# A change to a kernel

A Trainium2 kernel in Tile. Each change is traced through the code before it is run; then its result is given, and at the end why.

## The inputs

From the reference program:

~~~python
D_MODEL = 2048
BATCH = 1
SEQ = 256
DEPTH = 1
HEAD_DIM = 64
ATTN_WIDTH = D_MODEL // 2
N_Q_HEADS = ATTN_WIDTH // HEAD_DIM
N_KV_HEADS = N_Q_HEADS // 4
GQA_GROUP = N_Q_HEADS // N_KV_HEADS
N_BRANCH = 3
CMP_LEN = 32
CMP_STRIDE = 16
CMP_OVERLAP = CMP_LEN // CMP_STRIDE
SLC_LEN = 64
SLC_TOPK = 16
WINDOW = 512
Q_BLOCK = 64
CONV_CHANNELS = D_MODEL - ATTN_WIDTH
CONV_TAPS = 31
D_MIX = ATTN_WIDTH + CONV_CHANNELS
D_FF = ((8 * D_MODEL // 3 + 255) // 256) * 256
FFN_CONV_TAPS = 3
N_BUCKETS = 32
MAX_DISTANCE = 128
NORM_EPS = 1e-6
NEG_INF = -1e30
Q_COLS = ATTN_WIDTH
KV_COLS = N_BRANCH * 2 * N_KV_HEADS * HEAD_DIM
GATE_COLS = N_BRANCH * N_Q_HEADS
CONV_IN_COLS = 2 * CONV_CHANNELS
IN_COLS = Q_COLS + KV_COLS + GATE_COLS + CONV_IN_COLS
CHUNK = 64
Q_BLOCK_2 = 128
EPS = 1e-6
NEG_INF_2 = -1e30
MLA_HEADS = 16
MLA_Q_RANK = 768
MLA_KV_RANK = 512
MLA_NOPE = 128
MLA_ROPE = 64
MLA_V = 128
MLA_QK = MLA_NOPE + MLA_ROPE
ROPE_THETA = 10000.0
DIFF_HEADS = 8
def setup_inputs(seed=0):
    out = dict(first_inputs(seed))
    for name, value in second_inputs(seed + 1).items():
        if name != "x":
            out[name + "_2"] = value
    return out
def setup_inputs(seed=0):
    import zlib
    import numpy as np
    out = dict(_drawn_inputs(seed))
    spreads = {}
    factors = {'mix_norm_g': 3.949,
     'conv_b': 4.287,
     'conv_ln_g': 4.081,
     'conv_ln_b': 8.0,
     'ffn_norm_g': 3.248,
     'ffn_conv_b': 6.289,
     'attn_norm_g_2': 3.416,
     'b_gate_2': 21.687,
     'q_norm_g_2': 8.0,
     'kv_norm_g_2': 8.0,
     'lambda_k2_2': 4.734,
     'diff_norm_g_2': 24.047,
     'ffn_norm_g_2': 11.922,
     'final_norm_g_2': 21.855}
    for name, (base, spread) in spreads.items():
        noise = np.random.default_rng([zlib.crc32(name.encode()), seed]).standard_normal(out[name].shape)
        drawn = base * np.exp(spread * noise) if base else spread * noise
        out[name] = __import__('jax').numpy.asarray(drawn.astype(out[name].dtype))
    for name, factor in factors.items():
        out[name] = (out[name] * factor).astype(out[name].dtype)
    return out
~~~

## The kernel

This version passes the check below. Parts that the changes do not touch are left out, as marked.

~~~python
import math
from collections import deque
import numpy as np
import concourse.bass as bass
import concourse.tile as tile
from concourse import mybir
from concourse.masks import make_identity
F32 = mybir.dt.float32
F32R = mybir.dt.float32r
AF = mybir.ActivationFunctionType
ALU = mybir.AluOpType
AX = mybir.AxisListType
PSUM = bass.MemoryType.PSUM
DRAM = bass.MemoryType.DRAM
P = 128
T = 256
D = 2048
KT = D // P
DFF = 5632
FT = DFF // P
NG = 4
EPS = 1e-6
BIG = 3.0e38
NU = 65
AHEAD = 3
NRAW = 4
# ... lines 27 to 54 left out
class Pipe:
    def __init__(self):
        self.q = deque()
        self.later = []
    def push(self, *stages):
        self.q.append(stages)
    def busy(self):
        return bool(self.q) or any(self.later)
    def step(self):
        now = self.later.pop(0) if self.later else []
        if self.q:
# ... lines 66 to 68 left out
            for k, f in enumerate(unit[1:]):
                while len(self.later) <= k:
                    self.later.append([])
                if f:
                    self.later[k].append(f)
        for f in now:
            f()
    def drain(self):
        while self.busy():
            self.step()
class Acts:
    def __init__(self, pipe):
        self.d = {}
        self.pipe = pipe if callable(pipe) else lambda kt: pipe
    def get(self, kt):
        while kt not in self.d:
            assert self.pipe(kt).busy()
            self.pipe(kt).step()
        return self.d[kt]
    def put(self, kt, hi, lo):
        self.d[kt] = (hi, lo)
def body(tc, A, out, stop=None, dbg=None):
    nc = tc.nc
    pools = []
    def pool(**kw):
        cm = tc.tile_pool(**kw)
        p_ = cm.__enter__()
        pools.append(cm)
        return p_
    keep = pool(name="keep", bufs=1)
    big = pool(name="big", bufs=1)
    strm = pool(name="strm", bufs=4)
    sml = pool(name="sml", bufs=32)
    psA = pool(name="psA", bufs=4, space=PSUM)
    psB = pool(name="psB", bufs=3, space=PSUM)
    psO = pool(name="psO", bufs=1, space=PSUM)
    dram = pool(name="dram", bufs=1, space=DRAM)
    act, dve, pe, pool_e = nc.scalar, nc.vector, nc.tensor, nc.gpsimd
    cnt = [0]
    def nm(s):
        cnt[0] += 1
        return f"{s}{cnt[0]}"
    def U(s="u", dt=F32):
        return big.tile([P, 512], dt, name=nm(s), tag="U", bufs=NU)
    def two(t):
        return t.rearrange("p (a b) -> p a b", a=2)
    def small(s="s"):
        return sml.tile([P, 16], F32, name=nm(s), tag="sm")
    def bank(s="bg"):
        return psB.tile([P, 512], F32, name=nm(s), tag="bg")
    def mm(o, l, r, start=False, stop=False):
        pe.matmul(o, l, r, start=start, stop=stop, skip_group_check=True)
    items = []
    class Item:
        __slots__ = ("loads", "n", "mm", "post", "before", "raw", "hi", "lo", "pre")
    def add(loads, n, mmf, post=None, before=None, pre=None):
        it = Item()
        it.loads, it.n, it.mm, it.post, it.before, it.pre = loads, n, mmf, post, before, pre
        items.append(it)
    def wsrc(w, k0, nk, c0, n):
        return w[k0 * P:(k0 + nk) * P, c0:c0 + n].rearrange("(k p) c -> p k c", p=P)
    def whole(src, nk, n):
        return [(lambda raw: raw[:, :nk * n].rearrange("p (k c) -> p k c", k=nk), src)]
    def xst(acc, x, hi, lo, n, first, last):
        xh, xl = x
        for t in range(2):
            o = acc[t][:, :n]
            l1, l2 = xh[:, t * P:(t + 1) * P], xl[:, t * P:(t + 1) * P]
            mm(o, l1, hi, start=first)
            mm(o, l1, lo)
            mm(o, l2, hi, stop=last)
    def group(w, c0, n, kts, X, post, nk=2, before=None):
        st = {}
        nch = len(kts) // nk
        def mk(j):
            def f(hi, lo):
                if j == 0:
                    st["acc"] = [psA.tile([P, 512], F32, name=nm("acc"), tag="acc")
                                 for _ in range(2)]
                h3 = hi[:, :nk * n].rearrange("p (k c) -> p k c", k=nk)
                l3 = lo[:, :nk * n].rearrange("p (k c) -> p k c", k=nk)
                for kk in range(nk):
                    xst(st["acc"], X.get(kts[j * nk + kk]), h3[:, kk], l3[:, kk], n,
                        j == 0 and kk == 0, j == nch - 1 and kk == nk - 1)
            return f
        for j in range(nch):
            ld = whole(wsrc(w, kts[j * nk], nk, c0, n), nk, n)
            add(ld, nk * n, mk(j), post=(lambda: post(st["acc"])) if j == nch - 1 else None,
                before=before if j == 0 else None)
    pipes = []
    def pump():
        for p_, rate in list(pipes):
            r = rate() if callable(rate) else rate
            for _ in range(r):
                if p_.busy():
                    p_.step()
    state = {"loaded": 0, "split": 0}
    def load_upto(m):
        while state["loaded"] < min(m, len(items)):
            it = items[state["loaded"]]
            if it.pre:
                it.pre()
            it.raw = strm.tile([P, 1024], F32, name=nm("raw"), tag="raw", bufs=NRAW)
            for dst, src in it.loads:
                nc.sync.dma_start(dst(it.raw), src)
            state["loaded"] += 1
    def split_upto(m):
        while state["split"] < min(m, len(items)):
            it = items[state["split"]]
            load_upto(state["split"] + 1)
            it.hi = strm.tile([P, 1024], F32R, name=nm("hi"), tag="hi", bufs=AHEAD + 1)
            it.lo = strm.tile([P, 1024], F32R, name=nm("lo"), tag="lo", bufs=AHEAD + 1)
            n = it.n
            act.copy(it.hi[:, :n], it.raw[:, :n])
            dve.tensor_tensor(it.lo[:, :n], it.raw[:, :n], it.hi[:, :n].bitcast(F32),
                              op=ALU.subtract)
            state["split"] += 1
            it.raw = None
            load_upto(state["split"] + NRAW)
    def run_items(a, b):
        for i in range(a, b):
            it = items[i]
            split_upto(i + 1 + AHEAD)
            if it.before:
                it.before()
            it.mm(it.hi, it.lo)
            it.hi = it.lo = None
            pump()
            if it.post:
                it.post()
    ident = keep.tile([P, P], F32, name="ident")
    make_identity(nc, ident)
    avg = keep.tile([P, P], F32, name="avg")
    pool_e.memset(avg, 1.0 / 1024)
    late = keep.tile([P, 1], F32, name="late")
    gates = keep.tile([P, 2, 48], F32, name="gates")
    kc = keep.tile([P, 4, 16], F32, name="kc")
    nlam = keep.tile([P, 1], F32, name="nlam")
    dg8 = keep.tile([P, 2], F32, name="dg8")
    rstd = keep.tile([P, 2], F32, name="rstd")
    rsq = keep.tile([P, 2], F32, name="rsq")
    rs1 = keep.tile([P, 2], F32, name="rs1")
    xs = [keep.tile([P, D], F32, name=f"xs{t}") for t in range(2)]
    cols = keep.tile([P, 736], F32, name="cols")
    rows = [
        [("mix_norm_g", 0, 16)],
        [("attn_norm_g_2", 0, 16), ("ffn_norm_g", 0, 16), ("ffn_norm_g_2", 0, 16),
         ("q_norm_g_2", 0, 6), ("kv_norm_g_2", 0, 4), ("diff_norm_g_2", 0, 2),
         ("cmp_pos", 0, 32), ("conv_b", 0, 8), ("conv_ln_g", 0, 8), ("conv_ln_b", 0, 8)],
        [("conv_w", 0, 128)],
        [("conv_w", 128, 120)],
        [("ffn_conv_w", 0, 128)],
        [("ffn_conv_w", 128, 128)],
        [("ffn_conv_w", 256, 8), ("ffn_conv_b", 0, 88)],
    ]
    offs, first_col = {}, []
    o_ = 0
    for blk in rows:
        first_col.append(o_)
        for name, r0, n in blk:
            offs.setdefault(name, o_)
            o_ += n
    def col(name, i):
        c = offs[name] + i
        return cols[:, c:c + 1]
    def load_rows(bi, eng):
        v = U("rows")
        o = 0
        for name, r0, n in rows[bi]:
            a = A[name]
            eng.dma_start(v[o:o + n, :P], bass.AP(tensor=a.tensor, offset=a.offset + r0 * P,
                                                  ap=[[P, n], [1, P]]))
            o += n
        return bi, v, o
    def turn_rows(bi, v, n):
        b = bank("rowsT")
        pe.transpose(b[:, :n], v[:n, :P], ident[:n, :n])
        act.copy(cols[:, first_col[bi]:first_col[bi] + n], b[:, :n])
    def bcast_row(eng, dst, a, o, n):
        eng.dma_start(dst, bass.AP(tensor=a.tensor, offset=a.offset + o, ap=[[0, P], [1, n]]))
    def w2d(name):
        a = A[name]
        return a[0] if len(a.shape) == 3 else a
    urgent = Pipe()
    pipes.append((urgent, 1))
    def newton_rstd(r, v, n):
        s = small("sq")
        act.sqrt(s[:, :n], v)
        dve.reciprocal(r, s[:, :n])
        t = small("nt")
        dve.tensor_tensor(t[:, :n], r, r, op=ALU.mult)
        dve.tensor_tensor(t[:, :n], t[:, :n], v, op=ALU.mult)
        dve.tensor_scalar(t[:, :n], t[:, :n], -0.5, 1.5, op0=ALU.mult, op1=ALU.add)
        dve.tensor_tensor(r, r, t[:, :n], op=ALU.mult)
    def mean_sq(ss, ng, n):
        v = small("ms")
        dve.tensor_reduce(v[:, :2], ss[:, :2 * ng].rearrange("p (t g) -> p t g", t=2),
                          axis=AX.X, op=ALU.add)
        dve.tensor_scalar(v[:, :2], v[:, :2], 1.0 / n, EPS, op0=ALU.mult, op1=ALU.add)
        return v
    def turn4(src, c0, c1=None):
        b = bank("tr")
        for kk, c in enumerate((c0, c0 + P if c1 is None else c1)):
            for t in range(2):
                pe.transpose(b[:, kk * T + t * P: kk * T + (t + 1) * P], src[t][:, c:c + P],
                             ident)
        return b
    def turn_split(X, kt, src, c0, gain=None):
        b = turn4(src, c0)
        hi, lo = U("xh", F32R), U("xl", F32R)
        h, l = two(hi), two(lo)
        if gain is None:
            act.copy(hi, b)
            dve.tensor_tensor(lo, b, hi.bitcast(F32), op=ALU.subtract)
        else:
            for kk in range(2):
                act.activation(h[:, kk], two(b)[:, kk], AF.Copy, scale=gain(kt + kk))
            for kk in range(2):
                dve.scalar_tensor_tensor(l[:, kk], two(b)[:, kk], gain(kt + kk),
                                         h[:, kk].bitcast(F32), op0=ALU.mult, op1=ALU.subtract)
        for kk in range(2):
            X.put(kt + kk, h[:, kk], l[:, kk])
    def turn_plain(dst, src, c0, c1=None):
        act.copy(dst, turn4(src, c0, c1))
    def split_into(X, kt, f32tile):
        hi, lo = U("sh", F32R), U("sl", F32R)
        act.copy(hi, f32tile)
        dve.tensor_tensor(lo, f32tile, hi.bitcast(F32), op=ALU.subtract)
        for kk in range(2):
            X.put(kt + kk, two(hi)[:, kk], two(lo)[:, kk])
    def take(acc, scale, s="e", n=512):
        res = []
        for t in range(2):
            u = U(s)
            act.activation(u[:, :n], acc[t][:, :n], AF.Copy, scale=scale[:, t:t + 1])
            res.append(u)
        return res
    def square_sum(src, n, acc):
        j = U("junk")
        act.activation(j[:, :n], src, AF.Square, accum_out=acc)
    def xsl(t, n):
        return xs[t][:, n * 512:(n + 1) * 512]
    def residual(n, ss):
        def post(acc):
            for t in range(2):
                dve.tensor_tensor(xsl(t, n), acc[t], xsl(t, n), op=ALU.add)
            if ss is not None:
                for t in range(2):
                    square_sum(xsl(t, n), 512, ss[:, t * NG + n:t * NG + n + 1])
        return post
    def turn_group(X, n, gain):
        for j in range(2):
            urgent.push(lambda j=j: turn_split(X, 4 * n + 2 * j, xs, n * 512 + j * T, gain))
    def finish_norm(ss):
        v = mean_sq(ss, NG, D)
        newton_rstd(rstd, v[:, :2], 2)
    def boundary(n, ss, X, gain):
        r = residual(n, ss)
        def post(acc):
            r(acc)
            turn_group(X, n, gain)
            if n == NG - 1:
                finish_norm(ss)
        return post
    x_in = A["x"][0]
    xT = Acts(urgent)
    ss1 = small("ss1")
    allk = list(range(KT))
    def load_x(n):
        for t in range(2):
            nc.sync.dma_start(xsl(t, n), x_in[t * P:(t + 1) * P, n * 512:(n + 1) * 512])
    def start_piece(n):
        for j in range(2):
            turn_split(xT, 4 * n + 2 * j, xs, n * 512 + j * T, lambda kt: col("mix_norm_g", kt))
        for t in range(2):
            square_sum(xsl(t, n), 512, ss1[:, t * NG + n:t * NG + n + 1])
    v0 = load_rows(0, act)
    load_x(0)
    turn_rows(*v0)
    vs = [load_rows(bi, pool_e) for bi in (1, 2, 3)]
    pool_e.dma_start(late, A["c_late"])
    start_piece(0)
    w_in = w2d("w_in")
    sigs, us, ys = {}, {}, {}
    conv, attn = Pipe(), Pipe()
    mixT = Acts(lambda kt: conv if kt >= 8 else attn)
    def conv_gate(acc):
        for t in range(2):
            s = sigs[t] = U("sig")
            act.activation(s, acc[t], AF.Sigmoid, scale=rstd[:, t:t + 1])
    def conv_a(j):
        def post(acc):
            uu = []
            for t in range(2):
                u = U("ut")
                dve.scalar_tensor_tensor(u, acc[t], rstd[:, t:t + 1], sigs.pop(t), op0=ALU.mult,
                                         op1=ALU.mult)
                uu.append(u)
            for b in range(2):
                def f(b=b):
                    q = 2 * j + b
                    us[q], ys[q] = U("u"), U("y")
                    turn_plain(us[q], uu, b * T)
                    for k in range(30, -1, -1):
                        conv.push(lambda k=k: conv_tap(q, k))
                    if q == 3:
                        conv_norm()
                urgent.push(f)
        return post
    def conv_tap(q, k):
        u2, y2 = two(us[q]), two(ys[q])
        for kk in range(2):
            f = 2 * q + kk
            w = col("conv_w", k * 8 + f)
            if k == 30:
                act.activation(y2[:, kk], u2[:, kk], AF.Identity, scale=w, bias=col("conv_b", f))
            else:
                s = 30 - k
                dve.scalar_tensor_tensor(y2[:, kk, s:], u2[:, kk, :T - s], w, y2[:, kk, s:],
                                         op0=ALU.mult, op1=ALU.add)
    def conv_norm():
        st = {}
        def mean():
            b = st["m"] = bank("mean")
            for f in range(8):
                mm(b[:, :T], avg, two(ys[f // 2])[:, f % 2], start=f == 0, stop=f == 7)
        def center():
            mb = st.pop("m")[:, :T].unsqueeze(1).broadcast_to([P, 2, T])
            for q in range(4):
                dve.tensor_tensor(two(ys[q]), two(ys[q]), mb, op=ALU.subtract)
                s = st[q] = U("sqc")
                act.activation(s, ys[q], AF.Square)
        def var():
            b = st["v"] = bank("var")
            for f in range(8):
                mm(b[:, :T], avg, two(st[f // 2])[:, f % 2], start=f == 0, stop=f == 7)
        def rs():
            b = st.pop("v")
            v, s = U("v"), U("sd")
            r, t = v[:, T:], s[:, T:]
            dve.tensor_scalar(v[:, :T], b[:, :T], EPS, None, op0=ALU.add)
            act.sqrt(s[:, :T], v[:, :T])
            dve.reciprocal(r, s[:, :T])
            dve.tensor_tensor(t, r, r, op=ALU.mult)
            dve.tensor_tensor(t, t, v[:, :T], op=ALU.mult)
            dve.tensor_scalar(t, t, -0.5, 1.5, op0=ALU.mult, op1=ALU.add)
            dve.tensor_tensor(r, r, t, op=ALU.mult)
            st["r"] = r
        def scale(q):
            rb = st["r"].unsqueeze(1).broadcast_to([P, 2, T])
            y = ys[q]
            dve.tensor_tensor(two(y), two(y), rb, op=ALU.mult)
            for kk in range(2):
                f = 2 * q + kk
                act.activation(two(y)[:, kk], two(y)[:, kk], AF.Silu,
                               scale=col("conv_ln_g", f), bias=col("conv_ln_b", f))
        for f in (mean, center, None, var, rs, None):
            conv.push(f)
        for q in range(4):
            conv.push(lambda q=q: scale(q), lambda q=q: split_into(mixT, 8 + 2 * q, ys[q]))
    kd, V = {}, {}
    qT = {}
    def post_gates(acc):
        for t in range(2):
            act.activation(gates[:, t], acc[t][:, :48], AF.Sigmoid, scale=rstd[:, t:t + 1])
        g0 = gates[:, 0].rearrange("p (h b) -> p h b", b=3)[:, :, 0]
        dve.tensor_scalar(g0, g0, late, None, op0=ALU.mult)
        dve.tensor_scalar(rsq, rstd, 0.125, None, op0=ALU.mult)
    w1t, w2t = {}, {}
    Vc = []
    def load_cmp():
        for i in range(2):
            w1t[i] = [U("w1a"), U("w1b")]
            src = A["cmp_w1"][0, i].rearrange("(l p) c -> p l c", p=P)
            for e in range(2):
                pool_e.dma_start(w1t[i][e].rearrange("p (l c) -> p l c", l=8),
                                 src[:, e * 8:(e + 1) * 8])
            w2t[i] = U("w2")
            pool_e.dma_start(w2t[i][0:64, :64], A["cmp_w2"][0, i])
    def post_cmp(acc):
        e = take(acc, rstd)
        st = {}
        def gather(i):
            def f():
                av = two(turn4(e, i * T))
                X_ = U("cx")
                X4 = X_.rearrange("p (h t) -> p h t", h=4)
                for l in range(2):
                    for hh in range(2):
                        dst = X4[l * 64:(l + 1) * 64, hh::2, :]
                        src = av[hh * 64:(hh + 1) * 64, :, l::2]
                        act.copy(dst, src)
                XA = U("cxa")
                c = offs["cmp_pos"] + i * 16
# ... lines 463 to 470 left out
        def hidden(i):
            def f():
                b = st[("b", i)] = bank("hid")
                o = b[0:64, :60]
                for lp in range(16):
                    e_, m = divmod(lp, 8)
                    xv = st[i][e_].rearrange("p (h n b) -> p h n b", h=4, b=8)
                    w = w1t[i][e_].rearrange("p (l c) -> p l c", l=8)[:, m]
                    mm(o, w, xv[:, :, e_:e_ + 15, m], start=lp == 0, stop=lp == 15)
            return f
        def silu():
            hk_ = st["hk"] = U("hidk")
            act.activation(hk_[0:64, :60], st.pop(("b", 0))[0:64, :60], AF.Silu)
            hv = st["hv"] = U("hidv")
            pool_e.memset(hv[0:64], 0.0)
            h4 = hv.rearrange("p (h g n) -> p h g n", h=4, g=4)
            src = st.pop(("b", 1))[0:64, :60].rearrange("p (h n) -> p h n", h=4)
            for g in range(4):
                act.activation(h4[0:64, :, g, 0:15], src, AF.Silu)
        def outk():
            b = bank("kc")
            for h0 in (0, 64):
                mm(b[h0:h0 + 64, :60], w2t[0][0:64, :64], st["hk"][0:64, :60], start=True,
                   stop=True)
            act.copy(kc[:, :, :15], b[:, :60].rearrange("p (h n) -> p h n", h=4))
# ... lines 496 to 510 left out
        for f in (gather(0), gather(1), hidden(0), hidden(1), silu, None, outk, outv):
            urgent.push(f)
    def post_kv(br):
        def post(acc):
            v = V[br] = U("v")
            k = U("kt")
            for t in range(2):
                act.activation(two(k)[:, t], acc[t][:, :T], AF.Copy, scale=rstd[:, t:t + 1])
                act.activation(two(v)[:, t], acc[t][:, T:], AF.Copy, scale=rstd[:, t:t + 1])
            def f():
                b = two(turn4([two(k)[:, 0], two(k)[:, 1]], 0))
                tiles = kd[br] = [U("kd0"), U("kd1")]
                for hh in range(2):
                    h0, h1 = hh * 64, 64 - hh * 64
                    k3 = two(tiles[hh])
                    act.copy(k3[h0:h0 + 64], b[h0:h0 + 64])
                    act.copy(k3[h1:h1 + 64], b[h0:h0 + 64])
            urgent.push(f)
        return post
    gsc = dram.tile([16, P, 384], F32, name="gsc")
    Mt, grp = {}, {}
    def bias_rows():
# ... lines 533 to 536 left out
        def f():
            b = bank("g")
            mm(b[0:16, :384], r[0:32, :16], t[0:32, :384], start=True, stop=True)
            dve.tensor_tensor(m[0:16, :384], b[0:16, :384], m[0:16, :384], op=ALU.add)
            pool_e.dma_start(gsc, m[0:16, :384].unsqueeze(1).broadcast_to([16, P, 384]))
        for k in range(4):
            urgent.push(None)
        urgent.push(f)
    def load_M(hk):
        if hk > 3 or hk in Mt:
            return
        g_ = gsc[:, :, :]
        Mt[hk] = []
        for e in range(2):
            m = U("M")
            src = bass.AP(tensor=g_.tensor, offset=g_.offset + (4 * hk + 2 * e) * P * 384 + 127,
                          ap=[[383, P], [P * 384, 2], [1, T]])
            pool_e.dma_start(two(m), src)
            Mt[hk].append(m)
    def softmax_part(src, bias, dst, nmx, sums):
        dve.tensor_tensor_reduce(dst, src, bias, -1.0, BIG, op0=ALU.add, op1=ALU.min,
                                 accum_out=nmx)
        act.activation(dst, dst, AF.Exp, bias=nmx, scale=-1.0, accum_out=sums)
    def turn_probs(p_, s):
        b = bank("pt")
        pe.transpose(b[:, 0:P], p_[:, T:384], ident)
        pe.transpose(b[:, P:T], p_[:, 0:P], ident)
        pe.transpose(b[:, T:384], p_[:, P:T], ident)
        act.copy(s[:, :384], b[:, :384])
    def nsa_unit(hq, br):
# ... lines 567 to 570 left out
        def qk():
# ... lines 572 to 577 left out
            K = two(kd[br][hk % 2])[p0:p0 + 64, hk // 2]
            b = bank("s")
            mm(b[:, 0:T], q[:, P:], K, start=True, stop=True)
            mm(b[:, T:T + P], q[:, :P], K[:, :P], start=True, stop=True)
            M = two(Mt[hk][g // 2])[:, g % 2]
            pt = st["p"] = U("p")
            mx, sm = small("mx"), small("sm")
            nb = 2 - br
            j = nb - 1
            if br == 0:
                K_ = kc[p0:p0 + 64, hk]
                mm(b[:, 384:399], q[:, P:], K_[:, :15], start=True, stop=True)
                mm(b[:, 400:407], q[:, :P], K_[:, :7], start=True, stop=True)
                pc = grp[hk]["pc"][:, :T].rearrange("p (t g n) -> p t g n", t=2, g=4)
            softmax_part(b[:, 0:T], M, pt[:, 0:T], mx[:, nb + j:nb + j + 1],
                         sm[:, nb + j:nb + j + 1])
            softmax_part(b[:, T:384], M[:, P:], pt[:, T:384], mx[:, j:j + 1], sm[:, j:j + 1])
            if br == 0:
                softmax_part(b[:, 384:399], M[:, 31:T:16], pc[:, 1, g, :15], mx[:, 2:3],
                             sm[:, 2:3])
                softmax_part(b[:, 400:407], M[:, 159:T:16], pc[:, 0, g, :7], mx[:, 0:1],
                             sm[:, 0:1])
            st["sm"] = sm
            def norm():
                rg = small("rg")
                dve.reciprocal(rg[:, :2 * nb], sm[:, :2 * nb])
                r3 = rg[:, :2 * nb].rearrange("p (t b) -> p t b", t=2)
                c0 = hq * 3 + 2 * br
                dve.tensor_tensor(r3, r3, gates[:, :, c0:c0 + nb], op=ALU.mult)
                dve.tensor_scalar(pt[:, 0:T], pt[:, 0:T], rg[:, nb + j:nb + j + 1], None,
                                  op0=ALU.mult)
                dve.tensor_scalar(pt[:, T:384], pt[:, T:384], rg[:, j:j + 1], None, op0=ALU.mult)
                if br == 0:
                    dve.tensor_scalar(pc[:, 1, g, :15], pc[:, 1, g, :15], rg[:, 2:3], None,
                                      op0=ALU.mult)
                    dve.tensor_scalar(pc[:, 0, g, :7], pc[:, 0, g, :7], rg[:, 0:1], None,
                                      op0=ALU.mult)
            norm()
        def tr():
            s = st["pt"] = U("pts")
            turn_probs(st.pop("p"), s)
        def av():
            G = grp[hk]
            first = G["o"] is None
            if first:
                G["o"] = psO.tile([P, 512], F32, name=nm("o"), tag="o")
            o = two(G["o"])
            s = st.pop("pt")
            v = two(V[br])
            c = slice(g * 64, (g + 1) * 64)
            cv = slice(hk * 64, (hk + 1) * 64)
            mm(o[:, 0, c], s[:, 0:P], v[:, 0, cv], start=first)
            mm(o[:, 1, c], s[:, P:T], v[:, 0, cv])
            mm(o[:, 1, c], s[:, T:384], v[:, 1, cv])
        if not (br == 1 and g == 3):
            return [qk, tr, av]
        def av_pc():
            av()
            b = bank("pct")
            pc = grp[hk]["pc"]
            for t in range(2):
                pe.transpose(b[:, t * P:(t + 1) * P], pc[:, t * P:(t + 1) * P], ident)
            s = st["pct"] = U("pcts")
            act.copy(s[:, :T], b[:, :T])
        def pcav():
            o = two(grp[hk]["o"])
            s = st.pop("pct")
            v = two(Vc[hk // 2])[:, hk % 2]
            for t in range(2):
                mm(o[:, t], s[:, t * P:(t + 1) * P], v, stop=t == 1)
            e = st["o"] = U("oe")
            act.copy(e, grp.pop(hk)["o"])
        def otr():
            e = two(st.pop("o"))
            turn_split(mixT, 2 * hk, [e[:, 0], e[:, 1]], 0)
        return [qk, tr, av_pc, pcav, otr]
    def post_q(j):
        def post(acc):
            e = take(acc, rsq)
            for b in range(2):
                def f(b=b):
                    hk = 2 * j + b
                    qT[hk] = U("q")
                    turn_plain(qT[hk], e, b * T)
                    for hq in range(4 * hk, 4 * hk + 4):
                        for br in range(2):
                            attn.push(*nsa_unit(hq, br))
                urgent.push(f)
        return post
    for j in range(2):
        group(w_in, 3632 + j * 512, 512, allk, xT, conv_gate)
        group(w_in, 2608 + j * 512, 512, allk, xT, conv_a(j))
    for n in (1, 2, 3):
        items[2 * n].pre = lambda n=n: load_x(n)
        def bef(n=n):
            start_piece(n)
            if n == 3:
                finish_norm(ss1)
        items[2 * n - 1].before = bef
    items[8].before = lambda: [turn_rows(*v) for v in vs]
    items[10].before = bias_rows
    items[15].before = lambda: pipes.append((conv, lambda: RATE["conv"]))
    items[26].before = load_cmp
    RATE = {"conv": 2, "attn": 2}
    group(w_in, 2560, 48, allk, xT, post_gates, nk=16)
    group(w_in, 1024, 512, allk, xT, post_cmp)
    group(w_in, 1536, 512, allk, xT, post_kv(0))
    group(w_in, 2048, 512, allk, xT, post_kv(1))
    group(w_in, 0, 512, allk, xT, post_q(0),
          before=lambda: (load_M(0), pipes.append((attn, lambda: RATE["attn"]))))
    group(w_in, 512, 512, allk, xT, post_q(1))
    w_out = w2d("w_out")
    xT2 = Acts(urgent)
    ss2 = small("ss2")
    vf = []
    for n in range(NG):
        group(w_out, n * 512, 512, list(range(0, 4)), mixT, residual(n, None),
              before=(lambda: vf.extend(load_rows(bi, pool_e) for bi in (4, 5, 6)))
              if n == 0 else None)
    for n in range(NG):
        group(w_out, n * 512, 512, list(range(8, 16)), mixT, residual(n, None),
              before=(lambda: [turn_rows(*v) for v in vf]) if n == 2 else None)
    for n in range(NG):
        group(w_out, n * 512, 512, list(range(4, 8)), mixT,
              boundary(n, ss2, xT2, lambda kt: col("ffn_norm_g", kt)))
    hidT = Acts(urgent)
    sil = {}
    def taps3(src, y, f0):
        t2, y2 = two(src), two(y)
        for kk in range(2):
            f = f0 + kk
            c = lambda k: col("ffn_conv_w", k * 88 + f)
            act.activation(y2[:, kk], t2[:, kk], AF.Identity, scale=c(2),
                           bias=col("ffn_conv_b", f))
        for k, s in ((1, 1), (0, 2)):
            for kk in range(2):
                f = f0 + kk
                dve.scalar_tensor_tensor(y2[:, kk, s:], t2[:, kk, :T - s],
                                         col("ffn_conv_w", k * 88 + f), y2[:, kk, s:],
                                         op0=ALU.mult, op1=ALU.add)
    def ffn1_post(blk, gate):
        def post(acc):
            e = take(acc, rstd)
            for b in range(2):
                st = {}
                def f(b=b, st=st):
                    y = st["y"] = U("yf")
                    taps3(turn4(e, b * T), y, (44 if gate else 0) + 4 * blk + 2 * b)
                    if gate:
                        act.activation(y, y, AF.Silu)
                        sil[b] = y
                urgent.push(f)
                def g(b=b, st=st):
                    y = st["y"]
                    dve.tensor_tensor(y, y, sil.pop(b), op=ALU.mult)
                    split_into(hidT, 4 * blk + 2 * b, y)
                if not gate:
                    urgent.push(g)
        return post
    w_up = w2d("w_up")
    for blk in range(11):
        group(w_up, DFF + blk * 512, 512, allk, xT2, ffn1_post(blk, True))
        group(w_up, blk * 512, 512, allk, xT2, ffn1_post(blk, False))
    xT3 = Acts(urgent)
    ss3, ss4 = small("ss3"), small("ss4")
    w_down = w2d("w_down")
    gainb = {}
    def load_gain(name, n):
        g = gainb[n] = U("gb")
        bcast_row(nc.sync, g, A[name], n * 512, 512)
    def normed(n, ssa, ssb):
        def post(acc):
            g = gainb.pop(n)
            for t in range(2):
                dve.tensor_tensor(xsl(t, n), acc[t], xsl(t, n), op=ALU.add)
                square_sum(xsl(t, n), 512, ssa[:, t * NG + n:t * NG + n + 1])
            for t in range(2):
                dve.tensor_tensor(xsl(t, n), xsl(t, n), g, op=ALU.mult)
                if ssb is not None:
                    square_sum(xsl(t, n), 512, ssb[:, t * NG + n:t * NG + n + 1])
        return post
    def end_block1():
        v = mean_sq(ss3, NG, D)
        newton_rstd(rs1, v[:, :2], 2)
        w = small("w")
# ... lines 763 to 770 left out
        def fix(t):
            dve.tensor_scalar(xs[t], xs[t], rs1[:, t:t + 1], None, op0=ALU.mult)
        urgent.push(lambda: fix(0))
        urgent.push(lambda: fix(1))
    def down1(n):
        nr = normed(n, ss3, ss4)
        def post(acc):
            nr(acc)
            turn_group(xT3, n, lambda kt: col("attn_norm_g_2", kt))
            if n == NG - 1:
                end_block1()
        return post
    for n in range(NG):
        group(w_down, n * 512, 512, list(range(FT)), hidT, down1(n),
              before=lambda n=n: load_gain("final_norm_g", n))
    MS = 1.0 / math.sqrt(192.0)
    DS = 1.0 / math.sqrt(128.0)
# ... lines 788 to 791 left out
    mla, dif = Pipe(), Pipe()
    cqT, ckvT, ymT, ydT, mgT = Acts(urgent), Acts(urgent), Acts(mla), Acts(dif), Acts(urgent)
    B2 = {}
    def load_b2():
# ... lines 796 to 810 left out
        dve.tensor_scalar(dg8, cols[:, c:c + 2], 1.0 - LAMBDA0, None, op0=ALU.mult)
    def rope(dst, src, nh):
        cs = two(B2["cs"])[:, :, :P].rearrange("p t (k h c) -> p t k h c", k=2, h=2)
        s5 = src.rearrange("p t n (h c) -> p t n h c", h=2)
        d5 = dst.rearrange("p t n (h c) -> p t n h c", h=2)
        t_ = U("rt")
        t5 = t_[:, :4 * nh * 32].rearrange("p (t n h c) -> p t n h c", t=2, n=nh, h=2)
# ... lines 818 to 823 left out
        for t in range(2):
            dve.tensor_tensor(dst[:, t], dst[:, t],
                              t5[:, t].rearrange("p n h c -> p n (h c)"), op=ALU.add)
    def post_c(i):
        def post(acc):
            n = 320 if i == 2 else 512
            for t, c in enumerate(take(acc, rstd, "c", n)):
                craw[t][i] = c
                if i == 0:
                    square_sum(c, 512, ssq[:, 2 * t:2 * t + 1])
                elif i == 1:
                    square_sum(c[:, :T], T, ssq[:, 2 * t + 1:2 * t + 2])
                    square_sum(c[:, T:], T, sskv[:, 2 * t:2 * t + 1])
                else:
                    square_sum(c[:, :T], T, sskv[:, 2 * t + 1:2 * t + 2])
            if i == 2:
                chain()
        return post
    def chain():
# ... lines 843 to 846 left out
        def sc():
            for t in range(2):
                q, kv = r[:, t:t + 1], r[:, 2 + t:3 + t]
                for i, a, b, s in ((0, 0, 512, q), (1, 0, T, q), (1, T, 512, kv), (2, 0, T, kv)):
                    c = craw[t][i][:, a:b]
                    dve.tensor_scalar(c, c, s, None, op0=ALU.mult)
        urgent.push(sc)
        for j in range(5):
            i, c0 = divmod(j * T, 512)
            X, kt, g = (cqT, 2 * j, "q_norm_g_2") if j < 3 else (ckvT, 2 * (j - 3), "kv_norm_g_2")
            urgent.push(lambda X=X, kt=kt, g=g, i=i, c0=c0: turn_split(
                X, kt, [craw[0][i], craw[1][i]], c0, lambda k: col(g, k)))
        def kpe():
            kr = U("kr")
            src, dst = U("kp"), U("kq")
            s3 = src[:, :P].rearrange("p (t n c) -> p t n c", t=2, n=1)
            d4 = dst[:, :T].rearrange("p (t n c) -> p t n c", t=2, n=2)
            for t in range(2):
                dve.tensor_copy(s3[:, t, 0], craw[t][2][:, T:T + 64])
            rope(d4[:, :, 0:1], s3, 1)
            dve.tensor_copy(d4[:, :, 1:2], d4[:, :, 0:1])
            def g():
                b = bank("kr")
                for t in range(2):
                    pe.transpose(b[:, t * P:(t + 1) * P], dst[:, t * P:(t + 1) * P], ident)
                act.copy(kr[:, :T], b[:, :T])
                B2["kr"] = kr
            urgent.push(g)
        urgent.push(kpe)
    group(win2, 0, 512, allk, xT3, post_c(0), before=load_b2)
    group(win2, 512, 512, allk, xT3, post_c(1))
    group(win2, 1024, 320, allk, xT3, post_c(2))
    sg, bg = {}, {}
    def gate_group(br, n):
        def before():
            b = bg[(br, n)] = U("bgt")
            bcast_row(nc.sync, b, A["b_gate_2"], br * D + n * 512, 512)
        def post(acc):
            b = bg.pop((br, n))
            for t in range(2):
                s = U("sg")
                dve.scalar_tensor_tensor(s, acc[t], rstd[:, t:t + 1], b, op0=ALU.mult,
                                         op1=ALU.add)
                act.activation(s, s, AF.Sigmoid)
                sg[(br, n, t)] = s
        group(win2, 7488 + br * D + n * 512, 512, allk, xT3, post, before=before)
    gate_group(0, 0)
    pipes.append((mla, 1))
    uq, ukv = w2d("w_uq_2"), w2d("w_ukv_2")
    hp = {}
    def post_uq(p):
        def post(acc):
            h = hp[p] = {}
            e = [U("uq"), U("uq")]
            r = U("ur")
            r4 = r[:, :T].rearrange("p (t n c) -> p t n c", t=2, n=2)
            for t in range(2):
                act.activation(e[t][:, :384], acc[t][:, :384], AF.Copy, scale=MS)
            def f():
                qn = h["qn"] = U("qn")
                turn_plain(qn, e, 0, 192)
                for t in range(2):
                    src = e[t][:, :384].rearrange("p (n c) -> p n c", n=2)[:, :, P:]
                    dve.tensor_copy(r[:, T + t * P:T + (t + 1) * P].rearrange(
                        "p (n c) -> p n c", n=2), src)
                rope(r4, r[:, T:].rearrange("p (t n c) -> p t n c", t=2, n=2), 2)
            def g():
                qr = h["qr"] = U("qr")
                b = bank("qr")
                for t in range(2):
                    pe.transpose(b[:, t * P:(t + 1) * P], r[:, t * P:(t + 1) * P], ident)
                act.copy(qr[:, :T], b[:, :T])
            urgent.push(f)
            urgent.push(g)
        return post
    def post_ukv(p):
        def post(acc):
            h = hp[p]
            k, v = U("kt"), U("vm")
            h["v"] = v
            for t in range(2):
                a = two(acc[t])
                act.copy(two(k)[:, t].rearrange("p (h c) -> p h c", h=2), a[:, :, :P])
                act.copy(two(v)[:, t].rearrange("p (h c) -> p h c", h=2), a[:, :, P:])
            def f():
                kn = h["kn"] = U("kn")
                turn_plain(kn, [two(k)[:, 0], two(k)[:, 1]], 0)
                yb = {}
                for hh in range(2):
                    mla.push(*mla_head(p, hh, yb))
            urgent.push(f)
        return post
    def mla_head(p, hh, yb):
        st = {}
        p0 = hh * 64
        def qk():
            h = hp[p]
            b = bank("ms")
# ... lines 945 to 958 left out
            for t, o0, n in ((1, 0, T), (0, T, P)):
                dve.tensor_scalar(pt[:, o0:o0 + n], pt[:, o0:o0 + n], r[:, t:t + 1], None,
                                  op0=ALU.mult)
        def tr():
            s = st["pt"] = U("mpts")
            turn_probs(st.pop("p"), s)
        def av():
            s = st.pop("pt")
            v = two(hp[p]["v"])
            o = psO.tile([P, 512], F32, name=nm("mo"), tag="o")
            c = slice(hh * P, (hh + 1) * P)
            mm(o[:, :T], v[:, 0, c], s[:, :T], start=True)
            mm(o[:, P:T], v[:, 1, c], s[:, T:384], stop=True)
            if hh == 0:
                yb["h"], yb["l"] = U("ymh", F32R), U("yml", F32R)
            hi, lo = two(yb["h"])[:, hh], two(yb["l"])[:, hh]
            act.copy(hi, o[:, :T])
            dve.tensor_tensor(lo, o[:, :T], hi.bitcast(F32), op=ALU.subtract)
            ymT.put(2 * p + hh, hi, lo)
        return [qk, tr, av]
    for p in range(8):
        group(uq, p * 384, 384, list(range(6)), cqT, post_uq(p))
        group(ukv, p * 512, 512, list(range(4)), ckvT, post_ukv(p))
    for n in range(1, NG):
        gate_group(0, n)
    w_mla = w2d("w_mla_proj_2")
    mg = {}
    def post_mla(n):
        def post(acc):
            for t in range(2):
                m = mg[(n, t)] = sg.pop((0, n, t))
                dve.tensor_tensor(m, acc[t], m, op=ALU.mult)
        return post
    for n in range(NG):
        group(w_mla, n * 512, 512, allk, ymT, post_mla(n))
    pipes.append((dif, 1))
    dp = {}
    def post_dq(p, key, sc):
        def post(acc):
            e = take(acc, sc)
            h = dp.setdefault(p, {})
            h[key] = [U(key), U(key)]
            for b in range(2):
                urgent.push(lambda b=b: turn_plain(h[key][b], e, b * T))
        return post
    def post_dv(p):
        def post(acc):
            h = dp[p]
            h["dv"] = take(acc, rstd, "dv")
            h["ss"] = small("dss")
            h["o"] = [None, None]
            for hh in range(2):
                dif.push(*diff_head(p, hh))
        return post
    def diff_head(p, hh):
        st = {}
        hd = 2 * p + hh
        def qk(m):
            def f():
                h = dp[p]
# ... lines 1019 to 1043 left out
            return f
        def tr():
            s = st["pt"] = U("dpts")
            turn_probs(st.pop(0), s)
        def av():
            h = dp[p]
            s = st.pop("pt")
            v = h["dv"]
            o = psO.tile([P, 512], F32, name=nm("do"), tag="o")
            c = slice(hh * T, (hh + 1) * T)
            mm(o[:, :T], s[:, 0:P], v[0][:, c], start=True, stop=True)
            mm(o[:, T:], s[:, P:T], v[0][:, c], start=True)
            mm(o[:, T:], s[:, T:384], v[1][:, c], stop=True)
            e = h["o"][hh] = U("doe")
            act.copy(e, o)
            for t in range(2):
                square_sum(two(e)[:, t], T, h["ss"][:, 2 * hh + t:2 * hh + t + 1])
        def norm():
            h = dp[p]
            v = small("dvv")
            dve.tensor_scalar(v[:, :4], h["ss"][:, :4], 1.0 / T, EPS, op0=ALU.mult, op1=ALU.add)
            r = small("dr")
            newton_rstd(r[:, :4], v[:, :4], 4)
            for h_ in range(2):
                for t in range(2):
                    e = two(h["o"][h_])[:, t]
                    dve.tensor_scalar(e, e, r[:, 2 * h_ + t:2 * h_ + t + 1], None, op0=ALU.mult)
        def out_(h_):
            def f():
                e = two(dp[p]["o"][h_])
                turn_split(ydT, 4 * p + 2 * h_, [e[:, 0], e[:, 1]], 0,
                           lambda kt: dg8[:, kt % 2:kt % 2 + 1])
            return f
        if hh == 0:
            return [qk(0), qk(1), None, tr, None, av]
        return [qk(0), qk(1), None, tr, None, av, None, norm, None, out_(0), out_(1)]
    for p in range(4):
        group(win2, 1344 + p * 512, 512, allk, xT3, post_dq(p, "dq", rsq))
        group(win2, 3392 + p * 512, 512, allk, xT3, post_dq(p, "dk", rstd))
        group(win2, 5440 + p * 512, 512, allk, xT3, post_dv(p))
    for n in range(NG):
        gate_group(1, n)
    w_dif = w2d("w_diff_proj_2")
    def post_dif(n):
        def post(acc):
            ms = [mg.pop((n, t)) for t in range(2)]
            for t in range(2):
                s = sg.pop((1, n, t))
                dve.tensor_tensor(s, acc[t], s, op=ALU.mult)
                dve.tensor_tensor(ms[t], s, ms[t], op=ALU.add)
            for b in range(2):
                urgent.push(lambda b=b: turn_split(mgT, 4 * n + 2 * b, ms, b * T))
        return post
    for n in range(NG):
        group(w_dif, n * 512, 512, allk, ydT, post_dif(n))
    xT4 = Acts(urgent)
    ss5 = small("ss5")
    w_out2 = w2d("w_out_2")
    for n in range(NG):
        group(w_out2, n * 512, 512, allk, mgT,
              boundary(n, ss5, xT4, lambda kt: col("ffn_norm_g_2", kt)))
    hidT2 = Acts(urgent)
    w_g, w_u = w2d("w_ffn_gate_2"), w2d("w_ffn_up_2")
    def ffn2_gate(acc):
        for t in range(2):
            s = sil[t] = U("t")
            act.activation(s, acc[t], AF.Silu, scale=rstd[:, t:t + 1])
    def ffn2_up(blk):
        def post(acc):
            hs = []
            for t in range(2):
                s = sil.pop(t)
                dve.scalar_tensor_tensor(s, acc[t], rstd[:, t:t + 1], s, op0=ALU.mult,
                                         op1=ALU.mult)
                hs.append(s)
            for b in range(2):
                urgent.push(lambda b=b: turn_split(hidT2, 4 * blk + 2 * b, hs, b * T))
        return post
    for blk in range(11):
        group(w_g, blk * 512, 512, allk, xT4, ffn2_gate)
        group(w_u, blk * 512, 512, allk, xT4, ffn2_up(blk))
    ss6 = small("ss6")
    w_dn2 = w2d("w_ffn_down_2")
    o2 = out[0]
    def down2(n):
        nr = normed(n, ss6, None)
        def post(acc):
            nr(acc)
            if n == NG - 1:
                v = mean_sq(ss6, NG, D)
                newton_rstd(rstd, v[:, :2], 2)
                for k in range(NG):
                    for t in range(2):
                        r = rstd[:, t:t + 1]
                        if t == 0:
                            dve.tensor_scalar(xsl(t, k), xsl(t, k), r, None, op0=ALU.mult)
                        else:
                            act.activation(xsl(t, k), xsl(t, k), AF.Copy, scale=r)
                        (nc.sync if t == 0 else nc.scalar).dma_start(
                            o2[t * P:(t + 1) * P, k * 512:(k + 1) * 512], xsl(t, k))
        return post
    for n in range(NG):
        group(w_dn2, n * 512, 512, list(range(FT)), hidT2, down2(n),
              before=lambda n=n: load_gain("final_norm_g_2", n))
    run_items(0, len(items) if stop is None else stop)
    if dbg:
        dbg(locals())
    for cm in reversed(pools):
        cm.__exit__(None, None, None)
_INS = ["x", "rel_bias", "mix_norm_g", "w_in", "cmp_pos", "cmp_w1", "cmp_w2", "conv_w", "conv_b",
# ... lines 1154 to 1158 left out
def kernel(**inputs):
# ... lines 1160 to 1163 left out
    src = {k: np.ascontiguousarray(inputs[k]) for k in _INS}
    src.update(host_constants())
    for name, a in src.items():
        arrays[f"in_{name}"] = a
        args[name] = nc.dram_tensor(f"in_{name}", a.shape, mybir.dt.from_np(a.dtype),
                                    kind="ExternalInput").ap()
    out = nc.dram_tensor("out_0", (1, T, D), F32, kind="ExternalOutput").ap()
    with tile.TileContext(nc) as tc, tc.manual_schedule():
        body(tc, args, out)
    r = _run(nc, [arrays], core_ids=[0])
    return r.results[0]["out_0"]
~~~

## The check

Each version is built for the chip and then run in the instruction-level simulator with its race detector on. The run must end, and the outputs must be finite and agree with the reference within bounds. A version can fail by a data race, a semaphore race, a deadlock, NaN or inf, wrong values, a read of memory that it has not written, or a refusal by the build. The simulator fills memory that was never written with NaN and refuses most reads of bytes that still belong to an earlier tile. Tile gives a tile its slot at its first write; tiles of one tag take their slots in the order in which the code first writes them, while other ready work may be reordered; a deadlock over slots is found when the kernel is built.

## Change 1, to the kernel above

~~~diff
--- before.py
+++ after.py
@@ -124,6 +124,7 @@
     def add(loads, n, mmf, post=None, before=None, pre=None):
         it = Item()
         it.loads, it.n, it.mm, it.post, it.before, it.pre = loads, n, mmf, post, before, pre
+        it.raw = None
         items.append(it)
     def wsrc(w, k0, nk, c0, n):
         return w[k0 * P:(k0 + nk) * P, c0:c0 + n].rearrange("(k p) c -> p k c", p=P)
@@ -157,7 +158,7 @@
                 before=before if j == 0 else None)
     pipes = []
     def pump():
-        for p_, rate in list(pipes):
+        for p_, rate in list(reversed(pipes)):
             r = rate() if callable(rate) else rate
             for _ in range(r):
                 if p_.busy():
@@ -168,10 +169,16 @@
             it = items[state["loaded"]]
             if it.pre:
                 it.pre()
-            it.raw = strm.tile([P, 1024], F32, name=nm("raw"), tag="raw", bufs=NRAW)
+            if it.raw is None:
+                it.raw = strm.tile([P, 1024], F32, name=nm("raw"), tag="raw", bufs=NRAW)
+                for dst, src in it.loads:
+                    nc.sync.dma_start(dst(it.raw), src)
+            state["loaded"] += 1
+    def load_early(its):
+        for it in its:
+            it.raw = U("raw")
             for dst, src in it.loads:
-                nc.sync.dma_start(dst(it.raw), src)
-            state["loaded"] += 1
+                act.dma_start(dst(it.raw), src)
     def split_upto(m):
         while state["split"] < min(m, len(items)):
             it = items[state["split"]]
@@ -334,16 +341,13 @@
     xT = Acts(urgent)
     ss1 = small("ss1")
     allk = list(range(KT))
-    def load_x(n):
+    def load_x(a, n):
         for t in range(2):
-            nc.sync.dma_start(xsl(t, n), x_in[t * P:(t + 1) * P, n * 512:(n + 1) * 512])
-    def start_piece(n):
-        for j in range(2):
-            turn_split(xT, 4 * n + 2 * j, xs, n * 512 + j * T, lambda kt: col("mix_norm_g", kt))
-        for t in range(2):
-            square_sum(xsl(t, n), 512, ss1[:, t * NG + n:t * NG + n + 1])
+            nc.sync.dma_start(xs[t][:, a:a + n], x_in[t * P:(t + 1) * P, a:a + n])
+    def start_piece(j):
+        turn_split(xT, 2 * j, xs, j * T, lambda kt: col("mix_norm_g", kt))
     v0 = load_rows(0, act)
-    load_x(0)
+    load_x(0, T)
     turn_rows(*v0)
     vs = [load_rows(bi, pool_e) for bi in (1, 2, 3)]
     pool_e.dma_start(late, A["c_late"])
@@ -630,7 +634,7 @@
             mm(o[:, 1, c], s[:, P:T], v[:, 0, cv])
             mm(o[:, 1, c], s[:, T:384], v[:, 1, cv])
         if not (br == 1 and g == 3):
-            return [qk, tr, av]
+            return [qk, None, tr, None, av]
         def av_pc():
             av()
             b = bank("pct")
@@ -650,7 +654,7 @@
         def otr():
             e = two(st.pop("o"))
             turn_split(mixT, 2 * hk, [e[:, 0], e[:, 1]], 0)
-        return [qk, tr, av_pc, pcav, otr]
+        return [qk, None, tr, None, av_pc, None, pcav, None, otr]
     def post_q(j):
         def post(acc):
             e = take(acc, rsq)
@@ -667,19 +671,27 @@
     for j in range(2):
         group(w_in, 3632 + j * 512, 512, allk, xT, conv_gate)
         group(w_in, 2608 + j * 512, 512, allk, xT, conv_a(j))
+    items[1].pre = lambda: load_x(T, T)
     for n in (1, 2, 3):
-        items[2 * n].pre = lambda n=n: load_x(n)
-        def bef(n=n):
-            start_piece(n)
-            if n == 3:
-                finish_norm(ss1)
-        items[2 * n - 1].before = bef
+        items[2 * n].pre = lambda n=n: load_x(n * 512, 512)
+    for j in range(1, 8):
+        items[j - 1].before = lambda j=j: start_piece(j)
+    def start_norm(n):
+        for t in range(2):
+            square_sum(xsl(t, n), 512, ss1[:, t * NG + n:t * NG + n + 1])
+        if n == 3:
+            finish_norm(ss1)
+    for n in range(4):
+        urgent.push(None)
+        urgent.push(lambda n=n: start_norm(n))
     items[8].before = lambda: [turn_rows(*v) for v in vs]
     items[10].before = bias_rows
     items[15].before = lambda: pipes.append((conv, lambda: RATE["conv"]))
     items[26].before = load_cmp
     RATE = {"conv": 2, "attn": 2}
-    group(w_in, 2560, 48, allk, xT, post_gates, nk=16)
+    ig = len(items)
+    group(w_in, 2560, 48, allk, xT, post_gates, nk=8)
+    items[16].before = lambda: load_early(items[ig:ig + 2])
     group(w_in, 1024, 512, allk, xT, post_cmp)
     group(w_in, 1536, 512, allk, xT, post_kv(0))
     group(w_in, 2048, 512, allk, xT, post_kv(1))
~~~

### Trace

1. The diff, in order.
- `add` sets `it.raw = None`.
- `pump` walks `pipes` in reverse.
- `load_upto` skips the tile and the DMA when `raw` is already set. `load_early` fills tag "U" tiles by DMAs on the scalar queue.
- `start_piece(j)` now works on 256-column pieces of `xs`, and `load_x(a, n)` takes a start column and a width. The square sums move to `start_norm` on `urgent`.
- The `nsa_unit` stage lists gain `None` entries. This moves users of tags "p"/"pts" (tag U), "bg" and the psO tag "o".
- The `before`/`pre` hooks of items 0 to 7 change. The gate group goes from nk=16 to nk=8, and item 16 loads it early.

2. Early loads. The four conv groups have 16/2 = 8 items each, items 0 to 31, so `ig` = 32 and the gate group becomes items 32 and 33. Item 16 first calls `split_upto(20)`, and that reaches at most `load_upto(24)`. Could item 32 be loaded before `load_early` sets its `raw`? No, since 24 < 32. The destination is `raw[:, :nk * n]` with 8*48 = 384 columns of a 512-column tile. The split reads `it.raw[:, :n]` with n = 384, exactly the bytes loaded. For j=0 the group starts at kk=0, and for j=1 it stops at kk=7, over 16 kts. The DMA has no cast and is issued from the scalar engine, which the Trainium skill's "DMA: Bandwidth & Descriptors" allows for plain copies. The data is fp32 throughout.

3. The x pieces. Before the items run, `load_x(0, T)` brings columns 0..255 and the unchanged `start_piece(0)` turns them into kt 0 and 1. Item 0 runs `split_upto(4)`, and its splits call `load_upto` as far as 8. That runs the `pre` of items 1 (256..511), 2, 4 and 6 (512 columns each). Only then does `items[0].before` call `start_piece(1)`, which reads 256..511. A middle trip: item 3's before is `start_piece(4)`, reading 1024..1279, loaded by item 4's pre. The last is item 6 with `start_piece(7)`, giving kt 14 and 15 for item 7. All pieces precede their readers in code, and Tile adds the waits.

4. Is `rstd` ready for `conv_gate`? `urgent` holds None, norm 0, None, norm 1, None, norm 2, None, norm 3. It takes one step per item, so norm 3 with `finish_norm(ss1)` runs in the pump of item 7. In `run_items`, `pump()` precedes `it.post()`, so `conv_gate` reads a written `rstd`. All eight columns of `ss1` are written by n = 0..3. This one is sound.

5. Reversed pipes. After `post_q(0)`, `urgent` holds f(0) and f(1). At the next item attn is stepped first with nothing queued, then f(0) makes `qT[0]` and pushes 8 units. At the item after, attn takes two steps and f(1) pushes 8 more units. Every unit enters the queue after its `qT`. The attn queue therefore passes from hk=0 to hk=1 without a gap: 8 units at 2 steps per item last four items, and f(1) comes within one item of f(0).

6. Stage timing. `step` pops `later[0]`, then appends `unit[1:]` from index 0, so stage number i of a unit started at step s runs at step s+i. The lines that take the unit and call its first stage are left out, but the printed index arithmetic fixes the rest. Functions of one step run in order of unit age.
- Before the change the last unit of a group, [qk, tr, av_pc, pcav, otr], had pcav at s+3. The next unit, started at s+1, had av at s+3. The older unit was appended first, so pcav came before the next av.
- After the change pcav has index 6, so it runs at s+6. The next unit's av has index 4, so it runs at s+1+4 = s+5.

7. What does av touch at s+5? The last unit of hk=0 has g=3 and br=1; the next is hq=4, belonging to hk=1. Its `G = grp[hk]` is another entry (its creation lies in left-out lines, but `grp.pop(hk)` shows the key). With `G["o"] is None` it executes `psO.tile([P, 512], F32, name=nm("o"), tag="o")` and `mm(o[:, 0, c], s[:, 0:P], v[:, 0, cv], start=first)`. The pool is `psO = pool(name="psO", bufs=1, space=PSUM)`: one slot.

8. Who holds that slot? The hk=0 accumulator holds it. It is still to be written by pcav's `mm(o[:, t], s[:, t * P:(t + 1) * P], v, stop=t == 1)` and read by `act.copy(e, grp.pop(hk)["o"])`, both traced at s+6. The slot is released only after these accesses. So the new tile's first matmul waits for pcav's matmuls and the copy, while those matmuls stand behind it on TensorE. The Trainium skill's "TensorE: Matmul & The Clock Gate" says that MATMULs start and complete in program order and only LDWEIGHTS is pulled ahead, so the hardware cannot lift them past the waiting one.

9. Could the scheduler move pcav ahead? Its inputs are ready without the new accumulator: `st["pct"]` comes from av_pc at s+4. A free reordering could therefore in principle untie the knot. The kernel is traced under `tc.manual_schedule()`, whose name and the hand-built pipes point to the written order being kept. In that order the cycle is closed. It recurs at each group change with consecutive units.

10. Other users of these tags. "bg" has 3 banks, and each is read in the stage that fills it, so the spacing does not stretch them. In tag U, p and pts each live one step more, and two early raws live from item 16 to their splits near item 30. This is small growth, and no total can be formed with lines of `nsa_unit` and `post_cmp` left out. `mla_head` and `diff_head` use "o" within one av stage, so they add no overlap.

11. The loads, norms and early gate weights hold up. The fault met first is the one-slot psO tag: at s+5 the hk=1 accumulator asks for the bank that hk=0 releases only at s+6. No data is overwritten, because the slot wait protects it. The forecast is a slot deadlock, expected when the kernel is built. The remaining doubt is whether ready work is reordered around the stuck matmul.

Verdict before the run: it deadlocks (chance of passing: 8 in 100).

### Result

The version deadlocked.

~~~text
DeadlockException: Deadlock detected!
Tile o465_2512 (needed by I-2513, InstMatmult from kernel.py::120) is waiting for a slot of tag 'o' of pool 'psO' (bufs=1); all of that tag's slots are held by o391_2188.
Tile raw480_2562 (needed by I-2563, InstDMACopy from kernel.py::175) is waiting for a slot of tag 'raw' of pool 'strm' (bufs=4); all of that tag's slots are held by raw403_2230, raw420_2308, raw440_2392, raw459_2475.
If the tiles on a line above must be live at the same time, raise bufs= for their tag or give some of them another tag.
  line 1183, in kernel: with tile.TileContext(nc) as tc, tc.manual_schedule():
~~~

## Trying a fix

Steps 6 to 8 found it: `o465_2512` waits for the one `psO` slot, held by `o391_2188`, and the four held `raw` slots follow from that stall. The repair tried here puts `pcav` ahead of the next unit's `av`; dropping the `None` before it suffices and keeps the other gaps.

~~~diff
--- before.py
+++ after.py
@@ -655,5 +655,5 @@
             e = two(st.pop("o"))
             turn_split(mixT, 2 * hk, [e[:, 0], e[:, 1]], 0)
-        return [qk, None, tr, None, av_pc, None, pcav, None, otr]
+        return [qk, None, tr, None, av_pc, pcav, None, otr]
     def post_q(j):
         def post(acc):
~~~

`pcav` now has index 5 and runs at s+5, the same step as the next unit's `av`. The older unit's stage was appended first, so the old accumulator is copied out before the new tile is written. A second PSUM bank is not needed. The remaining risk is tag U: `p`, `pts` and the two early raws live longer among 65 slots, with some lines left out. That growth is small. Chance of passing: 88 in 100.

The patched version passed the check.

The run confirms that moving `pcav` to s+5, where it runs ahead of the next unit's `av`, removes the deadlock, though the patched version was not run on a chip. The patch cures the fault and gives up one thing, the gap between `av_pc`'s copy and `pcav`. Putting down the four held `raw` slots to that stall is an inference; the pass agrees with it. No run tested the other hunks alone.

## Why change 1 failed

The rule that decides the case is one slot with first writes in code order, on an engine whose written order `tc.manual_schedule()` keeps: the new accumulator's first matmul cannot start until the old tile's last access is over, and that access needs matmuls written later on TensorE. The rule comes from `bufs=1`, the check's text and the message. Before the change, `pcav` at s+3 met the next `av` at s+3, and the older unit ran first.

On a chip. The build stops while the instructions are being ordered, so no program exists and nothing reaches a chip.

The trace in hindsight. Step 6's arithmetic, with steps 7 and 8, decided it, and the recount agrees. Step 10 is false in "each is read in the stage that fills it": `mean` fills a "bg" bank that `center` reads in a later stage, `var` fills one that `rs` reads, and `hidden` fills one that `silu` reads. Step 6 is too wide in "Functions of one step run in order of unit age": only the functions of `now` do. No printed line calls a unit's first stage, so the left-out lines before `for k, f in enumerate(unit[1:])` must, and the newest unit's first stage then runs before those of `now`. `pcav` and `av` are both later stages, so this changes nothing here. Step 1 counts one item too many in "items 0 to 7": the hooks for the pieces of x end at item 6, and item 7 has none in either version. Step 9 guessed from the name of `tc.manual_schedule()` that the written order is kept; the result settles that nothing moved `pcav` ahead. Step 6 rested partly on left-out lines of `step`, and step 7 on the unseen creation of `grp[hk]`; the deadlock fits both, and so does the pass of the patched version, whose order within s+5 rests on the same lines. That the cycle "recurs at each group change" was not tested by a run.

To carry over. When stages of a software pipeline are spaced out, recompute the step of the last use of each tile and compare it with the step at which the tile that needs its slot is first written. With one slot that is the next tile of the tag. Where the two steps are equal, compare the order within the step.
